# A change to a kernel

A Trainium2 kernel in raw Bass. Each change is traced through the code before it is run; then its result is given, and at the end why.

## The inputs

From the reference program:

~~~python
D_MODEL = 1024
BATCH = 1
SEQ = 1024
DEPTH = 1
DEC_BATCH = 8
DEC_SEQ = 16
PAST_LEN = 256
CHUNK = 64
Q_BLOCK = 128
RET_HEADS = 8
RET_HD = 64
FOX_HEADS = 8
FOX_HD = 64
D_RET = RET_HEADS * RET_HD
D_FOX = FOX_HEADS * FOX_HD
D_MIX = D_RET + D_FOX
IN_COLS = 4 * D_RET + 3 * D_FOX + FOX_HEADS
SPLITS = [D_RET, 2 * D_RET, 3 * D_RET, 4 * D_RET, 4 * D_RET + D_FOX, 4 * D_RET + 2 * D_FOX, 4 * D_RET + 3 * D_FOX]
ROPE_BASE = 10000.0
N_KEYS = 128
N_EXPERTS = N_KEYS * N_KEYS
PEER_HEADS = 8
PEER_DKEY = 256
PEER_HALF = PEER_DKEY // 2
PEER_TOPK = 16
PEER_BLOCK = 128
EPS = 1e-6
kernel_name = 'retention_fox_peer_streaming_step'
F32 = jnp.float32
_drawn_inputs = setup_inputs
def setup_inputs(seed: int = 0) -> dict:
    key = jax.random.key(seed)
    ks = jax.random.split(key, 20)
    nrm = jax.random.normal
    return {
        'x_prompt': nrm(ks[0], (BATCH, SEQ, D_MODEL), F32),
        'x_sample': nrm(ks[1], (DEC_BATCH, DEC_SEQ, D_MODEL), F32),
        'cache_fox_k': nrm(ks[2], (DEPTH, DEC_BATCH, PAST_LEN, FOX_HEADS, FOX_HD), F32),
        'cache_fox_v': nrm(ks[3], (DEPTH, DEC_BATCH, PAST_LEN, FOX_HEADS, FOX_HD), F32),
        'cache_fox_logf': jax.nn.log_sigmoid(2.0 + nrm(ks[4], (DEPTH, DEC_BATCH, PAST_LEN, FOX_HEADS), F32)),
        'state_ret': 0.5 * nrm(ks[5], (DEPTH, DEC_BATCH, RET_HEADS, RET_HD, RET_HD), F32),
        'norm1_g': 1.0 + 0.02 * nrm(ks[6], (DEPTH, D_MODEL), F32),
        'w_in': nrm(ks[7], (DEPTH, D_MODEL, IN_COLS), F32) * (D_MODEL ** -0.5),
        'b_f': 2.0 + 0.5 * nrm(ks[8], (DEPTH, FOX_HEADS), F32),
        'fox_qn_g': 1.0 + 0.02 * nrm(ks[9], (DEPTH, FOX_HEADS, FOX_HD), F32),
        'fox_kn_g': 1.0 + 0.02 * nrm(ks[10], (DEPTH, FOX_HEADS, FOX_HD), F32),
        'ret_out_g': 1.0 + 0.02 * nrm(ks[11], (DEPTH, RET_HEADS, RET_HD), F32),
        'fox_out_g': 1.0 + 0.02 * nrm(ks[12], (DEPTH, FOX_HEADS, FOX_HD), F32),
        'w_out': nrm(ks[13], (DEPTH, D_MIX, D_MODEL), F32) * (D_MIX ** -0.5),
        'norm2_g': 1.0 + 0.02 * nrm(ks[14], (DEPTH, D_MODEL), F32),
        'peer_wq': nrm(ks[15], (DEPTH, D_MODEL, PEER_HEADS * PEER_DKEY), F32) * (D_MODEL ** -0.5),
        'peer_keys': nrm(ks[16], (DEPTH, 2, PEER_HEADS, N_KEYS, PEER_HALF), F32) * (PEER_HALF ** -0.5),
        'peer_u': nrm(ks[17], (DEPTH, N_EXPERTS, D_MODEL), F32) * (D_MODEL ** -0.5),
        'peer_v': nrm(ks[18], (DEPTH, N_EXPERTS, D_MODEL), F32) * (PEER_HEADS ** -0.5),
    }
def setup_inputs(seed=0):
    import zlib
    import numpy as np
    out = dict(_drawn_inputs(seed))
    spreads = {}
    factors = {'fox_qn_g': 3.387,
     'fox_kn_g': 2.723,
     'ret_out_g': 12.222,
     'fox_out_g': 7.645,
     'norm2_g': 7.889}
    for name, (base, spread) in spreads.items():
        noise = np.random.default_rng([zlib.crc32(name.encode()), seed]).standard_normal(out[name].shape)
        drawn = base * np.exp(spread * noise) if base else spread * noise
        out[name] = __import__('jax').numpy.asarray(drawn.astype(out[name].dtype))
    for name, factor in factors.items():
        out[name] = (out[name] * factor).astype(out[name].dtype)
    return out
~~~

## The kernel

This version passes the check below. Parts that the changes do not touch are left out, as marked.

~~~python
import math
import numpy as np
import concourse.bass as bass
from concourse import mybir
from contextlib import ExitStack
F32 = mybir.dt.float32
BF16 = mybir.dt.bfloat16
U32 = mybir.dt.uint32
I32 = mybir.dt.int32
ALU = mybir.AluOpType
ACT = mybir.ActivationFunctionType
AX = mybir.AxisListType
P = 128
D = 1024
KC = D // P
NP_TOK, NB, NS, PAST = 1024, 8, 16, 256
TILES = (NP_TOK + NB * NS) // P
PT = NP_TOK // P
ST = PT
NH, HD = 8, 64
GW = NH * HD
# ... lines 22 to 24 left out
TOPK, NKEY, PH = 16, 128, 8
GELU_C = 2.0 * math.sqrt(2.0 / math.pi)
def emit(nc, a):
    ctx = ExitStack()
    with ctx:
        def sb(name, shape, dt=F32):
            return ctx.enter_context(nc.sbuf_tensor(name, shape, dt))
        def flat(name, n):
            return sb(name, [P, n])
        Hreg = flat("Hreg", KC * P * TILES)
        Wreg = flat("Wreg", 2 * KC * GW)
        Rreg = flat("Rreg", 4 * TILES * GW)
        mixo = sb("mixo", [P, TILES, 2 * GW])
        Xreg = flat("Xreg", 4384)
# ... lines 39 to 45 left out
        ident = sb("ident", [P, P])
# ... lines 47 to 66 left out
        small = sb("small", [P, 64])
        def bc(ap, shape):
            return ap.to_broadcast(shape)
# ... lines 70 to 81 left out
                def sem(name):
                    used.append(nc.alloc_semaphore(f"{name}_{len(phases)}"))
                    return used[-1]
# ... lines 85 to 180 left out
        RQ, RK, RV, RG, FQ, FK, FV = range(7)
        def projection(groups):
            def body(block, sem, ps):
# ... lines 184 to 296 left out
                def _(act):
# ... lines 298 to 314 left out
                    for n, (g, t) in enumerate(steps):
# ... lines 316 to 326 left out
                        if g == RG:
# ... lines 328 to 334 left out
                            nc.scalar.activation(tmp[:, 2 + m % 2, :], z[n % 3][:, :], ACT.Exp,
                                                 scale=-1.0).then_inc(gate_exp, 1)
# ... lines 337 to 347 left out
                def _(pool):
                    steps_done = 0
                    for m, n in enumerate(normed):
# ... lines 351 to 357 left out
                        ins = nc.gpsimd.tensor_tensor(small[:, 32 + o:40 + o], small[:, 16 + o:24 + o],
# ... lines 359 to 367 left out
                def _(dve):
                    count = [0]
                    def link(ins):
                        count[0] += 1
                        ins.then_inc(link_sem, 1)
                        dve.wait_ge(link_sem, count[0])
# ... lines 374 to 382 left out
                    for n, (g, t) in enumerate(steps):
                        zn = z[n % 3][:, :]
                        kind = 0 if t < PT else 1
                        if g in (RQ, RK):
# ... lines 387 to 402 left out
                            if g == RQ:
                                if m >= 2:
                                    dve.wait_ge(tr_done, m - 1)
                                dst = tmp[:, 6 + m % 2, :]
                            else:
                                dst = kn[:, t, :]
# ... lines 409 to 412 left out
                        if g in (RG, FQ, FK):
# ... lines 414 to 430 left out
                            else:
# ... lines 432 to 437 left out
                                if g == FQ:
                                    if mt >= 2:
                                        dve.wait_ge(tr_done, mt - 1)
                                    dst = tmp[:, 6 + mt % 2, :]
                                else:
                                    dst = kn[:, t, :]
# ... lines 444 to 446 left out
        def phase_retention(block, sem, ps):
# ... lines 448 to 466 left out
            def _(sp):
# ... lines 468 to 482 left out
            def _(pe):
# ... lines 484 to 544 left out
            def _(dve):
                count = [0]
                def link(ins):
                    count[0] += 1
                    ins.then_inc(link_sem, 1)
                    dve.wait_ge(link_sem, count[0])
# ... lines 551 to 587 left out
            def _(act):
# ... lines 589 to 599 left out
        def phase_fox(block, sem, ps):
# ... lines 601 to 641 left out
            def _(sp):
# ... lines 643 to 659 left out
            def _(pe):
                def decay_rows(m):
                    h, half = m // 2, m % 2
# ... lines 663 to 785 left out
            def _(act):
                def rows(m):
                    act.wait_ge(cb_mm, m + 1)
                    h, half = m // 2, m % 2
# ... lines 790 to 795 left out
                for n in range(NSTEP + 2):
# ... lines 797 to 803 left out
                    if n < NSTEP:
# ... lines 805 to 808 left out
                        nc.scalar.activation(pr[:, n % 2, 0:w], sN[:, n % 2, 0:w], ACT.Exp, bias=mn[:, n % 4, 0:1],
                                             scale=-1.0, accum_out=mn[:, n % 4, 1:2]).then_inc(exp_done, 1)
# ... lines 811 to 817 left out
                def sample_exp(b):
# ... lines 819 to 821 left out
                    nc.scalar.activation(pn, S2[b % 2], ACT.Exp, bias=mn[:, 0, 0:1], scale=-1.0,
                                         accum_out=mn[:, 0, 1:2]).then_inc(sexp, 1)
# ... lines 824 to 838 left out
            def _(pool):
# ... lines 840 to 842 left out
            def _(dve):
# ... lines 844 to 847 left out
                nc.vector.tensor_tensor_scan(out=cs, data0=ones[0:64, 0:272], data1=lfs,
                                             initial=0.0, op0=ALU.mult, op1=ALU.add).then_inc(cs_done, 1)
# ... lines 850 to 856 left out
                def finish_outputs(r, half):
                    dve.wait_ge(otr_mm, 2 * r + half + 1)
                    dve.wait_ge(rl_done, PT * (2 * r + 2))
                    c = GW + 2 * r * HD
                    nc.vector.tensor_tensor(
# ... lines 862 to 864 left out
                        ALU.mult).then_inc(ofin, 1)
                for n in range(NSTEP + 3):
                    if n < NSTEP:
# ... lines 868 to 873 left out
                        nc.vector.tensor_tensor_reduce(out=sN[:, n % 2, 0:w], in0=sp_[n % 2][:, 0:w],
                                                       in1=cB[:, h % 2, 0:w], scale=1.0, scalar=3e38,
                                                       op0=ALU.add, op1=ALU.min,
                                                       accum_out=mn[:, n % 4, 0:1]).then_inc(ttr_done, 1)
# ... lines 878 to 900 left out
                def sample_softmax(b):
# ... lines 902 to 904 left out
                    nc.vector.reciprocal(mn[:, 0, 2:3], mn[:, 0, 1:2]).then_inc(srl, 1)
# ... lines 906 to 908 left out
                    nc.vector.tensor_scalar(pns, pn, mn[:, 0, 2:3], None, ALU.mult).then_inc(spn, 1)
# ... lines 910 to 919 left out
        wout = Wreg[:, :].rearrange("p (k c) -> p k c", k=KC)
        NSEG = 2 * PH
# ... lines 922 to 943 stand in the diff
            fidx = Xreg[:, X0 + 512:X0 + 768].rearrange("p (s n) -> p s n", s=NSEG)
            cval = Xreg[:, X0 + 768:X0 + 896].rearrange("p (h n) -> p h n", h=PH)
            ci = Xreg[:, X0 + 896:X0 + 1024].bitcast(U32).rearrange("p (h n) -> p h n", h=PH)
            cia = Xreg[:, X0 + 1024:X0 + 1152].bitcast(U32)
            cif = Xreg[:, X0 + 1152:X0 + 1408].rearrange("p (a n) -> p a n", a=2)
            idxf = cif[:, 0, :]
            sel = Xreg[:, X0 + 1408:X0 + 1664].rearrange("p (a n) -> p a n", a=2)
# ... lines 951 to 960 stand in the diff
            yp = ps("yp", [P, D])
# ... lines 962 to 966 left out
            xn = [mixo[:, t, :] for t in range(TILES)]
# ... lines 968 to 970 left out
            w_in, x_in, wq_in = [sem(f"w_in{k}") for k in range(KC)], [sem("x_in0"), sem("x_in1")], sem("wq_in")
            sq_done, ss_done, rs_done, mix_done = sem("sq_done"), sem("ss_done"), sem("rs_done"), sem("mix_done")
            t_mm, ev_a, ev_v, y_mm, x1_done = sem("t_mm"), sem("ev_a"), sem("ev_v"), sem("y_mm"), sem("x1_done")
# ... lines 974 to 995 stand in the diff
                    sp.dma_start(wout[:, k, :], a["w_out"][0, k * P:(k + 1) * P, :]).then_inc(w_in[k], 16)
                for t in range(2):
                    sp.dma_start(xt[t], a["x_prompt"][0, t * P:(t + 1) * P, :]).then_inc(x_in[t], 16)
                sp.dma_start(grow[:, :], a["norm2_g"].partition_broadcast(P)
                             .rearrange("p a c -> p (a c)")).then_inc(g2_in, 16)
# ... lines 1001 to 1006 stand in the diff
                    sp.wait_ge(xn_done, t + 1)
                    sp.dma_start(a["xn"][t], xn[t]).then_inc(xn_out[t % 2], 16)
                    if t + 2 < TILES:
                        sp.wait_ge(x1_out[t % 2], 16 * (t // 2 + 1))
                        src = a["x_prompt"][0, (t + 2) * P:(t + 3) * P, :] if t + 2 < PT else \
                            a["x_sample"].rearrange("b t d -> (b t) d")
                        sp.dma_start(xt[t % 2], src).then_inc(x_in[t % 2], 16)
# ... lines 1014 to 1030 stand in the diff
                            a["y_prompt"][0, (t - 1) * P:t * P, :]
                        sp.dma_start(dst, xb).then_inc(out_done, 16)
                        sp.wait_ge(out_done, 16 * t)
                        if t < TILES:
# ... lines 1035 to 1063 stand in the diff
                        rsqrt(small[:, 60:61], small[:, 58:59], small[:, 56:57], 1.0 / D, nhalf[:, 0:1], xrs)
                    for m in (2 * t, 2 * t + 1):
                        if m < TILES:
                            o = 8 * (m % 2)
                            pool.wait_ge(ss_done, m + 1)
                            rsqrt(small[:, 32 + o:40 + o], small[:, 16 + o:24 + o], small[:, o:o + 8], 1.0 / HD,
                                  nhalf[:, :], rs_done)
# ... lines 1071 to 1086 stand in the diff
                    act.wait_ge(R["xt_mm"], t + 1)
                    nc.scalar.copy(xT[:, 0:4, :], tp[:, 0:4, :])
                    nc.scalar.copy(xT[:, 4:8, :], tp[:, 4:8, :]).then_inc(R["xt_ev"], 1)
                def copy_q(t, b):
                    act.wait_ge(R["q_mm"], 4 * t + b + 1)
                    nc.scalar.copy(qsb[:, b % 2, :], qflat[b % 2]).then_inc(R["q_cp"], 1)
                def evacuate_q(t, b):
                    act.wait_ge(R["qt_mm"], 4 * t + b + 1)
                    nc.scalar.copy(qTs[:, 4 * b:4 * b + 4, :], spp[b % 2][:, :, :]).then_inc(R["q_ev"], 1)
                def move_q(t, part):
                    for f, b in QUERY_STEPS[part]:
                        (copy_q if f == "q" else evacuate_q)(t, b)
                def evacuate_s(t, b):
                    act.wait_ge(R["s_mm"], 4 * t + b + 1)
                    nc.scalar.copy(sc[:, 4 * b:4 * b + 4, :], spp[b][:, :, :]).then_inc(R["s_ev"], 1)
# ... lines 1102 to 1125 stand in the diff
                        act.wait_ge(xrs, t)
                    nc.scalar.activation(xn[t], xt[t % 2], ACT.Square, accum_out=small[:, 56:57]).then_inc(xsq, 1)
                for t in range(TILES + 2):
                    if 1 <= t <= TILES:
                        act.wait_ge(t_mm, t)
                        nc.scalar.copy(mT[t - 1][:, 0:4, :], tp[:, 0:4, :]).then_inc(ev_a, 1)
# ... lines 1132 to 1142 left out
                    for m in (2 * t, 2 * t + 1):
                        if m < TILES:
# ... lines 1145 to 1191 stand in the diff
                        pe.wait_ge(R["q_ev"], 4 * t + b - 1)
                    for i in range(4):
                        last = nc.tensor.transpose(spp[b % 2][:, i, :], qsb[:, b % 2, i * P:(i + 1) * P], ident[:, :])
# ... lines 1195 to 1201 stand in the diff
                        for i in range(4):
                            s = 4 * b + i
# ... lines 1204 to 1229 stand in the diff
                        pe.wait_ge(ev_a, t)
                        pe.wait_ge(ev_v, t)
# ... lines 1232 to 1235 left out
                for t in range(TILES):
                    pe.wait_ge(ev_a, t + 1)
                    pe.wait_ge(ev_v, t + 1)
                    if t == ROUTE0:
                        pe.wait_ge(xn_done, 1)
                        turn_x(0, xn[0])
                        pe.wait_ge(R["xt_ev"], 1)
                    if t + 1 < TILES:
                        turn_mix(t + 1)
                    if t == ROUTE0 + 1:
                        pe.wait_ge(wq_in, 16 * (KC + 1))
# ... lines 1247 to 1250 left out
                        pe.wait_ge(R["s_ev"], 4)
                    if t >= 2:
                        pe.wait_ge(x1_done, t - 1)
                    for c in range(2):
                        for k in range(KC):
                            if t == 0 and c == 0:
                                pe.wait_ge(w_in[k], 16)
                            last = nc.tensor.matmul(oy[t % 2][c], mT[t][:, k, :], wout[:, k, 512 * c:512 * c + 512],
# ... lines 1259 to 1317 stand in the diff
                def rlink(ins):
                    rcount[0] += 1
                    ins.then_inc(R["rlink"], 1)
                    dve.wait_ge(R["rlink"], rcount[0])
                def route(t):
                    cand2 = sc2.rearrange("p (h a) n -> p h (a n)", a=2)
                    dve.wait_ge(R["s_ev"], 4 * t + 4)
# ... lines 1325 to 1375 left out
                    for h in range(PH):
                        last = nc.vector.max_index(ci[:, h, 8:16], cval[:, h, 8:16], cand2[:, h, :])
                        if h in (2, 5):
                            yield
# ... lines 1380 to 1385 stand in the diff
                    rlink(nc.vector.tensor_scalar(cia, cflat, 15, None, ALU.bitwise_and))
                    rlink(nc.vector.tensor_copy(cif[:, 1, :], cia))
# ... lines 1388 to 1391 left out
                    for half in range(2):
# ... lines 1393 to 1395 left out
                        rlink(nc.vector.tensor_tensor(oh4, oh4, bc(f4[:, :, half, :].unsqueeze(2),
                                                                   [P, PH, TOPK, TOPK]), ALU.mult))
# ... lines 1398 to 1417 stand in the diff
                    o = 8 * (t % 2)
                    dve.wait_ge(sq_done, t + 1)
                    nc.vector.tensor_reduce(small[:, o:o + 8], heads(sq), AX.X, ALU.add).then_inc(ss_done, 1)
                    dve.wait_ge(rs_done, t + 1)
                    nc.vector.tensor_tensor(heads(mixo[:, t, GW:]), heads(mixo[:, t, GW:]),
                                            bc(small[:, 32 + o:40 + o].unsqueeze(2), [P, NH, HD]),
                                            ALU.mult).then_inc(vlink, 1)
                    dve.wait_ge(vlink, t + 1)
                    nc.vector.tensor_tensor(mixo[:, t, GW:], mixo[:, t, GW:], gain_fox[:, :],
                                            ALU.mult).then_inc(mix_done, 1)
                first = route(0)
                for t in range(TILES + 2):
                    if 1 <= t <= TILES:
                        dve.wait_ge(t_mm, t)
                        nc.vector.tensor_copy(mT[t - 1][:, 4:8, :], tp[:, 4:8, :]).then_inc(ev_v, 1)
                    if t >= 2:
# ... lines 1434 to 1443 left out
                        nc.vector.scalar_tensor_tensor(out=xn[m], in0=xt[m % 2], scalar=small[:, 60:61],
                                                       in1=grow[:, :], op0=ALU.mult, op1=ALU.mult).then_inc(xn_done, 1)
# ... lines 1446 to 1450 left out
                            next(first, None)
                dve.wait_ge(xn_done, TILES)
# ... lines 1453 to 1474 stand in the diff
        program(phase_retention)
        program(projection([RG, FQ, FK, FV]))
# ... lines 1477 to 1479 left out
def shape_constants():
# ... lines 1481 to 1508 left out
    return {
        "c_ident": np.eye(P, dtype=f),
        "c_causal": causal.astype(f), "c_masks": np.concatenate([maskq, maskn], axis=1).astype(f),
         "c_cos": np.cos(ang).astype(f),
        "c_nsin": (-np.sin(ang)).astype(f), "c_psin": np.sin(ang).astype(f),
# ... lines 1514 to 1523 stand in the diff
         ("new_fox_k_s", (1, NB, NS, NH, HD)), ("new_fox_v_s", (1, NB, NS, NH, HD)),
         ("new_fox_logf_s", (1, NB, NS, NH)), ("new_state_ret_s", (1, NB, NH, HD, HD))]
def kernel(**inputs):
# ... lines 1527 to 1529 left out
    data = {n: np.ascontiguousarray(inputs[n]) for n in _DIRECT}
    data["cache_lf_t"] = np.ascontiguousarray(
        np.asarray(inputs["cache_fox_logf"])[0].transpose(0, 2, 1).reshape(NB * NH, PAST))
    data["keys_t"] = np.ascontiguousarray(
# ... lines 1534 to 1539 stand in the diff
        arrays[f"in_{name}"] = v
        a[name] = nc.dram_tensor(f"in_{name}", v.shape, mybir.dt.from_np(v.dtype), kind="ExternalInput").ap()
    for name, shape in _OUTS:
        a[name] = nc.dram_tensor(f"out_{name}", shape, F32, kind="ExternalOutput").ap()
    a["xn"] = nc.dram_tensor("xn_scratch", (TILES, P, D), F32, kind="Internal").ap()
    a["x1"] = nc.dram_tensor("x1_scratch", (TILES, P, D), F32, kind="Internal").ap()
# ... lines 1546 to 1548 left out
~~~

## The check

Each version is built for the chip and then run in the instruction-level simulator with its race detector on. The run must end, and the outputs must be finite and agree with the reference within bounds. A version can fail by a data race, a semaphore race, a deadlock, NaN or inf, wrong values, a read of memory that it has not written, or a refusal by the build. The simulator fills memory that was never written with NaN and refuses most reads of bytes that still belong to an earlier tile.

## Change 1, to the kernel above

~~~diff
--- before.py
+++ after.py
@@ -922,22 +922,18 @@
         wq = Rreg[:, 0:KC * 2048].rearrange("p (k c) -> p k c", k=KC)
         keysT = Rreg[:, 16384:18432].rearrange("p (s n) -> p s n", s=NSEG)
         def phase_peer(block, sem, ps):
-            NU = NV = 8
-            VQ = NV // 4
-            NW = 16
-            xcur = [Hreg[:, i * D:(i + 1) * D] for i in range(2)]
-            xb = Hreg[:, 3 * D:4 * D]
-            idxV = Hreg[:, 2 * D:2 * D + 3 * P].bitcast(I32).rearrange("p (a n) -> p a n", a=3)
-            wT = Hreg[:, 2 * D + 3 * P:2 * D + 4 * P]
+            NR = 8
+            xrep = Hreg[:, 0:4 * D].rearrange("p (j d) -> p j d", j=4)
             xT = Hreg[:, 4096:5120].rearrange("p (k n) -> p k n", k=KC)
             qTs = Hreg[:, 5120:7168].rearrange("p (s n) -> p s n", s=NSEG)
             sc = Hreg[:, 7168:9216].rearrange("p (s n) -> p s n", s=NSEG)
             sc2 = qTs
             mflat = mixo[:, :, :].rearrange("p t c -> p (t c)")
-            vb = mflat[:, 0:NV * D].rearrange("p (s d) -> p s d", s=NV)
-            ub = Wreg[:, 0:NU * D].rearrange("p (s d) -> p s d", s=NU)
-            idxU = Xreg[:, 0:2 * P].bitcast(I32)
-            gate2 = Xreg[:, 2 * P:4 * P]
+            xb = mflat[:, 8 * D:9 * D]
+            ring = [Wreg[:, 2 * i * D:2 * (i + 1) * D] for i in range(4)] + [mflat[:, 2 * i * D:2 * (i + 1) * D]
+                                                                             for i in range(4)]
+            idxH = Xreg[:, 0:2 * P].bitcast(I32).rearrange("p (a k j) -> p a k j", a=2, j=4)
+            gateH = Xreg[:, 2 * P:4 * P].rearrange("p (a k j) -> p a k j", a=2, j=4)
             X0 = 4 * P
             vals = Xreg[:, X0:X0 + 256].rearrange("p (s n) -> p s n", s=NSEG)
             idx = Xreg[:, X0 + 256:X0 + 512].bitcast(U32).rearrange("p (s n) -> p s n", s=NSEG)
@@ -951,10 +947,13 @@
             ef = Xreg[:, X0 + 1664:X0 + 1792].rearrange("p (h n) -> p h n", h=PH)
             ssum = Xreg[:, X0 + 1792:X0 + 1808]
             cand = Xreg[:, X0 + 1808:X0 + 3856].rearrange("p (h n) -> p h n", h=PH)
-            wz = sb("wz", [P, 32 * NW + 32])
+            xns = cand.rearrange("p h n -> p (h n)")[:, 1024:2048]
+            strips = sb("strips", [P, 2, 4, 32])
             dots = sb("dots", [P, 2, P])
             diag = sb("diag", [P, 4, P])
-            g1, g2, gx, gw = (diag[:, i, :] for i in range(4))
+            gel = sb("gel", [P, 2, 4, 4])
+            gate = sb("gate", [P, P])
+            e32 = sb("e32", [P, 32])
             tp = ps("btp", [P, 8, P])
             qp = [ps(f"qp{i}", [P, 4, P]) for i in range(2)]
             spp = [ps(f"spp{i}", [P, 4, P]) for i in range(2)] + qp
@@ -974,22 +973,18 @@
             pstep, vlink, g2_in = sem("pstep"), sem("vlink"), sem("g2_in")
             xsq, xrs, xn_done = sem("xsq"), sem("xrs"), sem("xn_done")
             x1_out, xn_out = [sem("x1_out0"), sem("x1_out1")], [sem("xn_out0"), sem("xn_out1")]
-            u_in = [sem(f"u_in{i}") for i in range(NU)]
-            v_in = [sem(f"v_in{i}") for i in range(VQ)]
-            u_used, v_used, wz_zero, wz_set = sem("u_used"), sem("v_used"), sem("wz_zero"), sem("wz_set")
-            gel1, gel2, gw_done, elink = (sem(x) for x in ("gel1", "gel2", "gw_done", "elink"))
-            wt_mm, wt_ev, it_mm, iv_done, iu_done = (sem(x) for x in ("wt_mm", "wt_ev", "it_mm", "iv_done", "iu_done"))
+            uv_in = [sem(f"uv_in{i}") for i in range(NR)]
+            dot_done, uv_free, strip_done = sem("dot_done"), sem("uv_free"), sem("strip_done")
+            gel1, gel2, elink = sem("gel1"), sem("gel2"), sem("elink")
+            e32_in, sel_done, gate_done, moved = sem("e32_in"), sem("sel_done"), sem("gate_done"), sem("moved")
+            g_moved, xr_in = sem("g_moved"), sem("xr_in")
             y_out, xb_in, out_done = sem("y_out"), sem("xb_in"), sem("out_done")
             names = ("xn_in", "xt_mm", "xt_ev", "q_mm", "q_cp", "qt_mm", "q_ev", "s_mm", "s_ev",
                      "csub", "gexp", "rlink")
             R = {n: sem("r_" + n) for n in names}
             ROUTE0 = 2
-            RLINKS, ELINKS = 22, 6
-            u_tab, v_tab = a["peer_u"][0], a["peer_v"][0]
-            def by_slot(ap):
-                return ap.rearrange("p (c j) -> p j c", j=4)
-            def by_token(ap):
-                return ap.rearrange("p (j c) -> p j c", j=4)
+            ROUTE_S, GATE_K = 52, 28
+            uv_tab = a["peer_uv"]
             @block.sync
             def _(sp):
                 for k in range(KC):
@@ -1001,6 +996,7 @@
                 for k in range(KC):
                     sp.dma_start(wq[:, k, :], a["peer_wq"][0, k * P:(k + 1) * P, :]).then_inc(wq_in, 16)
                 sp.dma_start(keysT, a["keys_t"]).then_inc(wq_in, 16)
+                sp.dma_start(e32[:, :], a["c_e32"]).then_inc(e32_in, 16)
                 for t in range(TILES):
                     sp.wait_ge(x1_done, t + 1)
                     sp.dma_start(a["x1"][t], xt[t % 2]).then_inc(x1_out[t % 2], 16)
@@ -1014,17 +1010,20 @@
                     if t == 0:
                         sp.wait_ge(xn_out[0], 16)
                         sp.wait_ge(x1_out[0], 16)
-                        sp.dma_start(xcur[0], a["xn"][0]).then_inc(R["xn_in"], 16)
-                        sp.dma_start(xb, a["x1"][0]).then_inc(xb_in, 16)
                 for i in range(2):
                     sp.wait_ge(xn_out[i], 16 * (5 - i))
                     sp.wait_ge(x1_out[i], 16 * (5 - i))
+                sp.dma_start(xb, a["x1"][0]).then_inc(xb_in, 16)
                 for t in range(TILES + 1):
+                    if t < TILES:
+                        if t >= 1:
+                            sp.wait_ge(dot_done, t * P)
+                        for b in range(4):
+                            sp.dma_start(xrep[32 * b:32 * b + 32], a["xn"][t].rearrange("(j i) d -> i j d", j=4)
+                                         ).then_inc(xr_in, 16)
                     if t + 1 < TILES:
-                        if t >= 1:
-                            sp.wait_ge(u_used, t * P)
-                            sp.wait_ge(R["xt_mm"], t)
-                        sp.dma_start(xcur[(t + 1) % 2], a["xn"][t + 1]).then_inc(R["xn_in"], 16)
+                        sp.wait_ge(sel_done, t + 1)
+                        sp.dma_start(xns, a["xn"][t + 1]).then_inc(R["xn_in"], 16)
                     if t >= 1:
                         sp.wait_ge(y_out, t)
                         dst = a["y_sample"].rearrange("b t d -> (b t) d") if t - 1 == ST else \
@@ -1035,29 +1034,20 @@
                             sp.dma_start(xb, a["x1"][t]).then_inc(xb_in, 16)
             @block.gpsimd
             def _(pool):
-                def gather_u(t, s):
+                def gather(t, s):
                     n = t * P + s
-                    if n >= NU:
-                        pool.wait_ge(u_used, n - NU + 1)
+                    if n >= NR and n % 4 == 0:
+                        pool.wait_ge(uv_free, n // 4 - 1)
                     nc.gpsimd.indirect_dma_start(
-                        ub[:, n % NU, :], None, u_tab,
-                        bass.IndirectOffsetOnAxis(ap=idxU[:, (t % 2) * P + s:(t % 2) * P + s + 1], axis=0)
-                    ).then_inc(u_in[n % NU], 16)
-                def gather_v(t, s):
-                    n = t * P + s
-                    if n >= NV and n % 4 == 0:
-                        pool.wait_ge(v_used, n // 4 - VQ + 1)
-                    nc.gpsimd.indirect_dma_start(
-                        vb[:, n % NV, :], None, v_tab,
-                        bass.IndirectOffsetOnAxis(ap=idxV[:, t % 3, s:s + 1], axis=0)
-                    ).then_inc(v_in[n // 4 % VQ], 16)
+                        ring[n % NR], None, uv_tab,
+                        bass.IndirectOffsetOnAxis(ap=idxH[:, t % 2, s // 4, s % 4:s % 4 + 1], axis=0)
+                    ).then_inc(uv_in[n % NR], 16)
                 steps_done = [0]
                 def rsqrt(out, tmp, ssq, scale, half, done):
                     nc.gpsimd.tensor_scalar(tmp, ssq, scale, EPS, ALU.mult, ALU.add).then_inc(pstep, 1)
                     steps_done[0] += 1
                     pool.wait_ge(pstep, steps_done[0])
                     nc.gpsimd.tensor_tensor(out, tmp, half, ALU.pow).then_inc(done, 1)
-                nc.gpsimd.memset(wz[:, :], 0.0).then_inc(wz_zero, 1)
                 for t in range(TILES + 2):
                     if t >= 2:
                         pool.wait_ge(xsq, t - 1)
@@ -1071,16 +1061,10 @@
                 pool.wait_ge(y_mm, TILES)
                 for i in range(2):
                     pool.wait_ge(xn_out[i], 16 * (5 - i))
-                for t in range(TILES + 1):
-                    if t < TILES:
-                        pool.wait_ge(iu_done, t + 1)
-                    if t >= 1:
-                        pool.wait_ge(iv_done, t)
+                for t in range(TILES):
+                    pool.wait_ge(moved, 16 * (t + 1))
                     for s in range(P):
-                        if t < TILES:
-                            gather_u(t, s)
-                        if t >= 1:
-                            gather_v(t - 1, s)
+                        gather(t, s)
             @block.scalar
             def _(act):
                 def evacuate_x(t):
@@ -1102,24 +1086,16 @@
                 def gate_exp(t):
                     act.wait_ge(R["csub"], t + 1)
                     nc.scalar.activation(ef, ef, ACT.Exp).then_inc(R["gexp"], 1)
-                def turned_numbers(t):
-                    act.wait_ge(it_mm, t + 1)
-                    nc.scalar.copy(by_slot(idxV[:, t % 3, :]), by_token(tp[:, 0, :])).then_inc(iv_done, 1)
-                def gelu_exp(t):
-                    act.wait_ge(gel1, t + 1)
-                    nc.scalar.activation(g2, g1, ACT.Exp, scale=-1.0).then_inc(gel2, 1)
-                def turned_weights(t):
-                    act.wait_ge(wt_mm, t + 1)
-                    if t >= 1:
-                        act.wait_ge(wz_set, 16 * t)
-                    nc.scalar.copy(by_slot(wT), by_token(tp[:, 4, :])).then_inc(wt_ev, 1)
-                    act.wait_ge(wt_ev, t + 1)
-                def set_weights(t, k):
-                    n = 16 * t + k
-                    if n >= 2:
-                        act.wait_ge(v_used, 2 * n - 2)
-                    o = 31 + 32 * 8 * (k % 2)
-                    nc.scalar.copy(wz[:, o:o + 32 * 8:32], wT[:, 8 * k:8 * k + 8]).then_inc(wz_set, 1)
+                def move_blocks(t, done, src, dst, sem_moved):
+                    act.wait_ge(done, t + 1)
+                    for b in range(4):
+                        for j in range(4):
+                            nc.scalar.copy(dst[32 * b:32 * b + 32, t % 2, :, j],
+                                           src[32 * j:32 * j + 32, 32 * b:32 * b + 32]).then_inc(sem_moved, 1)
+                def gelu_tanh(t, k):
+                    n = 32 * t + k
+                    act.wait_ge(gel1, n + 1)
+                    nc.scalar.activation(gel[:, n % 2, 2, :], gel[:, n % 2, 1, :], ACT.Tanh).then_inc(gel2, 1)
                 def square(t):
                     act.wait_ge(x1_done, t + 1)
                     if t >= 1:
@@ -1145,47 +1121,46 @@
                             if m >= 1:
                                 act.wait_ge(ss_done, m)
                             nc.scalar.activation(sq, mixo[:, m, GW:], ACT.Square).then_inc(sq_done, 1)
-                act.wait_ge(x1_out[1], 16 * 4)
-                turned_numbers(0)
-                act.wait_ge(wz_zero, 1)
-                for t in range(TILES + 1):
-                    for s in range(P):
+                move_blocks(0, sel_done, idxf, idxH, moved)
+                move_blocks(0, gate_done, gate, gateH, g_moved)
+                for t in range(TILES):
+                    for k in range(32):
                         if t < TILES - 1:
-                            if s == 6:
+                            if k == 1:
                                 evacuate_x(t + 1)
-                            elif s == 22:
-                                move_q(t + 1, 0)
-                            elif s == 38:
-                                move_q(t + 1, 1)
-                            elif s == 54:
+                            elif k in (4, 6, 8, 10):
+                                copy_q(t + 1, (k - 4) // 2)
+                            elif k in (5, 7, 9, 11):
+                                evacuate_q(t + 1, (k - 5) // 2)
+                            elif k == 12:
                                 for b in range(4):
                                     evacuate_s(t + 1, b)
-                            elif s == 126:
+                            elif k == GATE_K - 1:
                                 gate_exp(t + 1)
-                        if t >= 1 and s % 8 == 0:
-                            set_weights(t - 1, s // 8)
-                    if t < TILES - 1:
-                        turned_numbers(t + 1)
-                    if t < TILES:
-                        gelu_exp(t)
-                        turned_weights(t)
+                            elif k == GATE_K:
+                                move_blocks(t + 1, sel_done, idxf, idxH, moved)
+                            elif k == GATE_K + 1:
+                                move_blocks(t + 1, gate_done, gate, gateH, g_moved)
+                        gelu_tanh(t, k)
             @block.tensor
             def _(pe):
                 def turn_x(t, src):
                     for k in range(KC):
                         last = nc.tensor.transpose(tp[:, k, :], src[:, k * P:(k + 1) * P], ident[:, :])
                     last.then_inc(R["xt_mm"], 1)
-                def query(t, b):
-                    if b == 0:
+                def query(t, b, half):
+                    if b == 0 and half == 0:
                         pe.wait_ge(R["xt_ev"], t + 1)
-                    if b >= 2:
-                        pe.wait_ge(R["q_cp"], 4 * t + b - 1)
-                    elif t >= 1:
-                        pe.wait_ge(R["s_ev"], 4 * t)
-                    for k in range(KC):
+                    if half == 0:
+                        if b >= 2:
+                            pe.wait_ge(R["q_cp"], 4 * t + b - 1)
+                        elif t >= 1:
+                            pe.wait_ge(R["s_ev"], 4 * t)
+                    for k in range(4 * half, 4 * half + 4):
                         last = nc.tensor.matmul(qflat[b % 2], xT[:, k, :], wq[:, k, 512 * b:512 * b + 512],
                                                 start=(k == 0), stop=(k == KC - 1))
-                    last.then_inc(R["q_mm"], 1)
+                    if half:
+                        last.then_inc(R["q_mm"], 1)
                 def turn_q(t, b):
                     pe.wait_ge(R["q_cp"], 4 * t + b + 1)
                     if b >= 2:
@@ -1195,7 +1170,11 @@
                     last.then_inc(R["qt_mm"], 1)
                 def queries(t, part):
                     for f, b in QUERY_STEPS[part]:
-                        (query if f == "q" else turn_q)(t, b)
+                        if f == "q":
+                            query(t, b, 0)
+                            query(t, b, 1)
+                        else:
+                            turn_q(t, b)
                 def key_scores(t):
                     pe.wait_ge(R["q_ev"], 4 * t + 4)
                     for b in range(4):
@@ -1204,26 +1183,18 @@
                             last = nc.tensor.matmul(spp[b][:, i, :], qTs[:, s, :], keysT[:, s, :],
                                                     start=True, stop=True)
                         last.then_inc(R["s_mm"], 1)
-                def turn_numbers(t):
-                    pe.wait_ge(iu_done, t + 1)
-                    nc.tensor.transpose(tp[:, 0, :], idxf, ident[:, :]).then_inc(it_mm, 1)
-                def turn_weights(t):
-                    pe.wait_ge(gw_done, t + 1)
-                    nc.tensor.transpose(tp[:, 4, :], gw, ident[:, :]).then_inc(wt_mm, 1)
-                def add_v(t, q):
-                    n = 32 * t + q
-                    if q == 0 and t >= 1:
+                def add_v(t, k):
+                    n = 32 * t + k
+                    if k == 0 and t >= 1:
                         pe.wait_ge(y_out, t)
-                    pe.wait_ge(v_in[n % VQ], 64 * (n // VQ + 1))
-                    if q % 2 == 0:
-                        pe.wait_ge(wz_set, 16 * t + q // 2 + 1)
+                    pe.wait_ge(strip_done, n + 1)
                     for c in range(2):
                         for j in range(4):
-                            o = 31 - q + 32 * ((4 * q + j) % NW)
-                            last = nc.tensor.matmul(yp[32 * j:32 * j + 32, 512 * c:512 * c + 512], wz[:, o:o + 32],
-                                                    vb[:, (4 * n + j) % NV, 512 * c:512 * c + 512],
-                                                    start=(q == 0), stop=(q == 31))
-                    last.then_inc(v_used, 1)
+                            last = nc.tensor.matmul(yp[32 * j:32 * j + 32, 512 * c:512 * c + 512],
+                                                    strips[:, n % 2, j, :],
+                                                    ring[(4 * n + j) % NR][:, D + 512 * c:D + 512 * c + 512],
+                                                    start=(k == 0), stop=(k == 31))
+                    last.then_inc(uv_free, 1)
                 def turn_mix(t):
                     pe.wait_ge(mix_done, t + 1)
                     if t >= 1:
@@ -1259,59 +1230,55 @@
                                                     start=(k == 0), stop=(k == KC - 1))
                     last.then_inc(y_mm, 1)
                 pe.wait_ge(x1_done, TILES)
-                turn_numbers(0)
-                for t in range(TILES + 1):
-                    for s in range(P):
+                for t in range(TILES):
+                    for k in range(32):
                         if t < TILES - 1:
-                            if s == 4:
-                                pe.wait_ge(R["xn_in"], 16 * t + 32)
-                                pe.wait_ge(iv_done, t + 1)
-                                if t >= 1:
-                                    pe.wait_ge(wt_ev, t)
-                                turn_x(t + 1, xcur[(t + 1) % 2])
-                            elif s == 20:
-                                queries(t + 1, 0)
-                            elif s == 36:
-                                queries(t + 1, 1)
-                            elif s == 52:
+                            if k == 1:
+                                pe.wait_ge(R["xn_in"], 16 * t + 16)
+                                turn_x(t + 1, xns)
+                            elif 3 <= k <= 10:
+                                query(t + 1, (k - 3) // 2, (k - 3) % 2)
+                            if k in (5, 7, 9, 11):
+                                turn_q(t + 1, (k - 5) // 2)
+                            if k == 12:
                                 key_scores(t + 1)
-                        if t >= 1 and s % 4 == 3:
-                            add_v(t - 1, s // 4)
-                    if t < TILES - 1:
-                        turn_numbers(t + 1)
-                    if t < TILES:
-                        turn_weights(t)
+                        add_v(t, k)
             @block.vector
             def _(dve):
                 def dot(t, s):
                     n = t * P + s
-                    dve.wait_ge(u_in[n % NU], 16 * (n // NU) + 16)
-                    nc.vector.scalar_tensor_tensor(out=ub[:, n % NU, :], in0=ub[:, n % NU, :], scalar=1.0,
-                                                   in1=xcur[t % 2], op0=ALU.mult, op1=ALU.mult,
-                                                   accum_out=dots[:, t % 2, s:s + 1]).then_inc(u_used, 1)
+                    dve.wait_ge(uv_in[n % NR], 16 * (n // NR) + 16)
+                    row = ring[n % NR][:, 0:D]
+                    nc.vector.scalar_tensor_tensor(out=row, in0=row, scalar=1.0, in1=xrep[:, s % 4, :],
+                                                   op0=ALU.mult, op1=ALU.mult,
+                                                   accum_out=dots[:, t % 2, s:s + 1]).then_inc(dot_done, 1)
                 links = [0]
                 def link(ins):
                     links[0] += 1
                     ins.then_inc(elink, 1)
                     dve.wait_ge(elink, links[0])
-                def gelu_in(t):
-                    x = dots[:, t % 2, :]
-                    dve.wait_ge(u_used, (t + 1) * P)
-                    link(nc.vector.scalar_tensor_tensor(out=g1, in0=x, scalar=GELU_C * 0.044715, in1=x,
+                def weigh(t, k):
+                    n = 32 * t + k
+                    x = dots[:, t % 2, 4 * k:4 * k + 4]
+                    g = gel[:, n % 2]
+                    dve.wait_ge(dot_done, 4 * n + 4)
+                    link(nc.vector.scalar_tensor_tensor(out=g[:, 0, :], in0=x, scalar=0.5 * GELU_C * 0.044715, in1=x,
                                                         op0=ALU.mult, op1=ALU.mult))
-                    link(nc.vector.scalar_tensor_tensor(out=g1, in0=g1, scalar=GELU_C, in1=x,
+                    nc.vector.scalar_tensor_tensor(out=g[:, 1, :], in0=g[:, 0, :], scalar=0.5 * GELU_C, in1=x,
+                                                   op0=ALU.add, op1=ALU.mult).then_inc(gel1, 1)
+                    if k == 0:
+                        dve.wait_ge(g_moved, 16 * (t + 1))
+                    link(nc.vector.scalar_tensor_tensor(out=g[:, 3, :], in0=x, scalar=0.5, in1=gateH[:, t % 2, k, :],
+                                                        op0=ALU.mult, op1=ALU.mult))
+                    dve.wait_ge(gel2, n + 1)
+                    link(nc.vector.scalar_tensor_tensor(out=g[:, 0, :], in0=g[:, 2, :], scalar=1.0, in1=g[:, 3, :],
                                                         op0=ALU.add, op1=ALU.mult))
-                    nc.vector.tensor_scalar_max(g1, g1, -80.0).then_inc(gel1, 1)
-                    link(nc.vector.tensor_tensor(gx, x, gate2[:, (t % 2) * P:(t % 2) * P + P], ALU.mult))
-                def gelu_out(t):
-                    dve.wait_ge(gel2, t + 1)
-                    link(nc.vector.tensor_scalar_add(g1, g2, 1.0))
-                    link(nc.vector.reciprocal(g2, g1))
-                    if t >= 1:
-                        dve.wait_ge(wt_mm, t)
-                    nc.vector.tensor_tensor(gw, g2, gx, ALU.mult).then_inc(gw_done, 1)
+                    if n >= 2:
+                        dve.wait_ge(uv_free, n - 1)
+                    nc.vector.tensor_tensor(strips[:, n % 2], bc(e32[:, :].unsqueeze(1), [P, 4, 32]),
+                                            bc(g[:, 0, :].unsqueeze(2), [P, 4, 32]), ALU.mult).then_inc(strip_done, 1)
                 def finish(t):
-                    dve.wait_ge(v_used, 32 * (t + 1))
+                    dve.wait_ge(uv_free, 32 * (t + 1))
                     dve.wait_ge(xb_in, 16 * t + 16)
                     nc.vector.tensor_tensor(xb, yp[:, :], xb, ALU.add).then_inc(y_out, 1)
                 rcount = [0]
@@ -1380,6 +1347,8 @@
                     rlink(last)
                     yield
                     cflat = ci.rearrange("p h n -> p (h n)")
+                    if t >= 1:
+                        dve.wait_ge(moved, 16 * t)
                     rlink(nc.vector.tensor_scalar(cia, cflat, 4, None, ALU.logical_shift_right))
                     rlink(nc.vector.tensor_copy(cif[:, 0, :], cia))
                     yield
@@ -1398,20 +1367,19 @@
                         yield
                         rlink(nc.vector.tensor_reduce(sel[:, half, :], oh, AX.X, ALU.add))
                         yield
-                    if t >= 1:
-                        dve.wait_ge(it_mm, t)
-                    rlink(nc.vector.scalar_tensor_tensor(out=idxf, in0=sel[:, 0, :], scalar=float(NKEY),
-                                                         in1=sel[:, 1, :], op0=ALU.mult, op1=ALU.add))
-                    nc.vector.tensor_copy(idxU[:, (t % 2) * P:(t % 2) * P + P], idxf).then_inc(iu_done, 1)
+                    nc.vector.scalar_tensor_tensor(out=idxf, in0=sel[:, 0, :], scalar=float(NKEY),
+                                                   in1=sel[:, 1, :], op0=ALU.mult, op1=ALU.add).then_inc(sel_done, 1)
                     nc.vector.tensor_tensor(ef, cval, bc(cval[:, :, 0:1], [P, PH, TOPK]), ALU.subtract
                                             ).then_inc(R["csub"], 1)
-                    yield
+                def gates(t):
                     dve.wait_ge(R["gexp"], t + 1)
                     rlink(nc.vector.tensor_reduce(ssum[:, 0:8], ef, AX.X, ALU.add))
                     rlink(nc.vector.reciprocal(small[:, 48:56], ssum[:, 0:8]))
-                    rlink(nc.vector.tensor_tensor(
-                        gate2[:, (t % 2) * P:(t % 2) * P + P].rearrange("p (h n) -> p h n", h=PH),
-                        ef, bc(small[:, 48:56].unsqueeze(2), [P, PH, TOPK]), ALU.mult))
+                    if t >= 1:
+                        dve.wait_ge(g_moved, 16 * t)
+                    nc.vector.tensor_tensor(gate[:, :].rearrange("p (h n) -> p h n", h=PH), ef,
+                                            bc(small[:, 48:56].unsqueeze(2), [P, PH, TOPK]),
+                                            ALU.mult).then_inc(gate_done, 1)
                 def heads(ap):
                     return ap.rearrange("p (h d) -> p h d", h=NH)
                 def normalise(t):
@@ -1453,22 +1421,23 @@
                 dve.wait_ge(x1_out[0], 16 * 5)
                 for _ in first:
                     pass
+                gates(0)
+                dve.wait_ge(e32_in, 16)
                 for t in range(TILES):
-                    dve.wait_ge(R["xn_in"], 16 * t + 16)
+                    dve.wait_ge(xr_in, 64 * (t + 1))
                     coming = route(t + 1) if t + 1 < TILES else iter(())
                     for s in range(P):
                         dot(t, s)
-                        if s == 1 and t >= 1:
-                            gelu_out(t - 1)
-                        if s == 4 and t >= 2:
-                            finish(t - 2)
-                        if s >= 68:
+                        if s % 4 == 3:
+                            weigh(t, s // 4)
+                        if s >= ROUTE_S and (s % 4 < 3 or s % 8 == 3):
                             next(coming, None)
-                    for _ in coming:
-                        pass
-                    gelu_in(t)
-                gelu_out(TILES - 1)
-                finish(TILES - 2)
+                        if s == 4 and t >= 1:
+                            finish(t - 1)
+                        if t + 1 < TILES and s == 4 * GATE_K + 1:
+                            for _ in coming:
+                                pass
+                            gates(t + 1)
                 finish(TILES - 1)
         program(phase_norm)
         program(projection([RQ, RK, RV]))
@@ -1514,10 +1483,11 @@
         "c_dec": np.ascontiguousarray(dec.transpose(2, 0, 1, 3)).astype(f), "c_sdec": sdec.astype(f),
         "c_bind": (n[:, None] // NS == np.arange(NB)[None, :]).astype(f),
         "c_iota": np.broadcast_to(np.arange(TOPK, dtype=f), (P, TOPK)).copy(),
+        "c_e32": (n[:, None] % 32 == np.arange(32)[None, :]).astype(f),
         "c_e8": e8.astype(f), "c_e64": e64.astype(f),
     }
 _DIRECT = ["x_prompt", "x_sample", "cache_fox_k", "cache_fox_v", "state_ret", "norm1_g", "w_in", "b_f", "fox_qn_g",
-           "fox_kn_g", "ret_out_g", "fox_out_g", "w_out", "norm2_g", "peer_wq", "peer_u", "peer_v"]
+           "fox_kn_g", "ret_out_g", "fox_out_g", "w_out", "norm2_g", "peer_wq"]
 _OUTS = [("y_prompt", (1, NP_TOK, D)), ("y_sample", (NB, NS, D)),
          ("new_fox_k_p", (1, 1, NP_TOK, NH, HD)), ("new_fox_v_p", (1, 1, NP_TOK, NH, HD)),
          ("new_fox_logf_p", (1, 1, NP_TOK, NH)), ("new_state_ret_p", (1, 1, NH, HD, HD)),
@@ -1534,6 +1504,7 @@
         np.asarray(inputs["peer_keys"])[0].transpose(3, 1, 0, 2).reshape(P, 2 * PH, NKEY))
     data["c_wff"] = np.ascontiguousarray(
         np.asarray(inputs["w_in"])[0, :, 7 * GW:].reshape(KC, P, NH).transpose(1, 0, 2))
+    data["peer_uv"] = np.concatenate([np.asarray(inputs["peer_u"])[0], np.asarray(inputs["peer_v"])[0]], axis=1)
     data.update(shape_constants())
     arrays, a = {}, {}
     for name, v in data.items():
~~~

### Trace

1. The diff, hunk by hunk.
   - Layout: `xrep` takes Hreg 0:4096, `xb` takes mixo tile 8, and `ring` is 8 slots of 2·D over Wreg and mixo tiles 0..7. `idxH` and `gateH` take Xreg 0:512, `xns` takes the upper half of `cand`. `strips`, `gel`, `gate`, `e32` are new and `wz` goes.
   - Semaphores: `uv_in[8]`, `dot_done`, `uv_free`, `strip_done`, `sel_done`, `gate_done`, `moved`, `g_moved`, `xr_in`, `e32_in` replace the u/v/wz/turn set.
   - SP: loads `e32`, then `xrep`, `xns`, `xb` per tile.
   - Pool: one gather of a 2048-wide row per slot, and no memset.
   - ACT: `move_blocks`, `gelu_tanh`, finer query evacuation.
   - PE: queries in halves, `add_v` in the current tile, no weight or number transposes.
   - DVE: `weigh` every four dots, `gates` split out of `route`.
   - Host: `c_e32` and `peer_uv`; the output list is unchanged.

2. Does the new token mapping give the right sum? `move_blocks` sets dst[32b+i, k, j] = src[32j+i, 32b+k]. Partition 32b+i at step s=4k+j therefore holds an expert of token 32j+i. `xrep[32b:32b+32]` loaded by "(j i) d -> i j d" puts token 32j+i at [32b+i, j], and `dot` uses `xrep[:, s % 4, :]`. The strip is e32·w, so output column c sums p with p%32==c and lands on `yp[32*j:32*j+32]`, token 32j+c. The four b and 32 k cover all 128 experts. The mapping agrees.

3. The gelu constants: g0 = a·0.044715·x², g1 = (g0+a)·x with a = 0.5·GELU_C = sqrt(2/pi). Then (tanh+1)·(0.5·x·gate). This is the tanh gelu. `gel[:, n%2]` is [P,4,4] and every index fits. The integer write from an fp32 ScalarE copy has the form the old `turned_numbers` had.

4. Ring reuse. n=8: `pool.wait_ge(uv_free, n // 4 - 1)` is 1, so group 0 (slots 0..3) has been multiplied. n=12 waits for 2, n=1148 (the last group) for 286, which covers slots 1140..1143. `uv_free` follows `strip_done`, which follows `dot_done`, so the in-place U product is over too. `uv_in[n%8]` is waited at 16·(n//8)+16, and the next increment on that semaphore needs `uv_free` first; only one gather per semaphore is in flight.

5. Who held those bytes before? Wreg 0:8192 was `wout`; `pool.wait_ge(y_mm, TILES)` follows its last matmul. mixo held `xn`; pool waits on both `xn_out` totals (80, 64). PE read `xn[0]` in `turn_x(0, xn[0])` before the last y matmul. `xb` on tile 8 is loaded by SP after the same waits. `xrep` follows all `x1_out` and `xn_out` waits; the placement of `xt` is left out, but those waits outlast its uses.

6. `idxH` and `gateH`. `move_blocks(t+1)` at tile t, k=28 overwrites the half used in tile t-1. ACT has passed `gelu_tanh(t, 27)`, hence DVE finished all dots of t-1, each after its gather's `uv_in`. `gateH` reads are linked, so the same chain orders them. `idxf` is rewritten by `route(t)` only after `dve.wait_ge(moved, 16 * t)`, and `gate` only after `g_moved` 16·t. That closes both directions.

7. `xns` within `cand`. SP loads it after `sel_done` t+1, issued when the linked reads of `cand` in `route(t)` are past. The next `route` writes `cand` after `s_ev`, which follows `turn_x` through queries and scores. The load for t+2 waits `sel_done` t+2, later still. `xn_in` reaches 16(t+1) at trip t, as PE expects.

8. Strips and `yp`. A strip slot is rewritten after `uv_free` n-1, so group n-2 is done. Each j is one quadrant and each c one bank of `yp`, so `start=(k == 0)` clears only its own region; the Trainium skill's PSUM page gives the zero region as bank times written quadrants. Transposes and queries between the groups go to `tp`, `spp`, `qp`. `finish(t-1)` reads after `uv_free` 32t, and `add_v(t,0)` waits `y_out` t: no bank conflict.

9. Query pipeline at tile t: halves at k=3..10, `turn_q` at 5, 7, 9, 11, ACT copies at 4, 6, 8, 10 and evacuations at 5, 7, 9, 11. `query(2,0)` at k=7 needs `q_cp` for b=0 (ACT k=4). `turn_q(2)` at k=9 needs the copy at k=8 and the evacuation at k=5. Scores at k=12 need the evacuation at k=11. Each wait points to an earlier k, or to an instruction before `add_v` in the same k.

10. Could SP or the tile border lock? At trip t SP waits `dot_done` 128t, loads `xrep`, then `xns`, then waits `y_out` t. `finish(t-1)` sits at s=4 and needs only `xrep` and an `xb` loaded one trip earlier. PE reaches k=1 after `add_v(t,0)`, which needs that `finish`; `weigh(t,1)` at s=7 comes after it. At s=4 only `weigh(t,0)` precedes, and it needs nothing of tile t's `add_v`. It moves on.

11. Could `gate_exp` lock? ACT runs `gate_exp(t+1)` at k=27 before `gelu_tanh(t,27)`, and `weigh(t,27)` at s=111 needs that tanh. So `csub` of `route(t+1)` must come by s=110. Calls of `next` for s=52..110: 59 steps, 14 of them with s%4==3, 7 of those kept, so 52 calls. The generator therefore must have at most 51 yields. Lines 1325 to 1375 are left out, so the total is not printed; the printed yields are a handful. The final drain at s=113 comes too late to help. The removed yield after `csub` lowers the total. The spacing rule looks fitted to a known count, but no printed line closes it.

12. `gates(t+1)` at s=113 needs `gexp`, done at ACT k=27. ACT's move of the gate at k=29 comes before tanh 29, which `weigh` asks for at s=119, after s=113. The order holds. `gate_exp(0)` is not in the printed lines, yet the old drained generator waited for it, so it is in unchanged code.

13. Same-engine hazards: `dots` is read after `dot_done` 4n+4, `g0`, `g3` are linked, `g1` goes to ACT by `gel1`, and `e32` is waited by `e32_in`. `xr_in` gains 64 per tile from four DMAs, and the next four start only after the dots. Space: 256+32+128+32=448 words replace `wz`'s 544, so SBUF shrinks. ScalarE copies start at multiples of 32 partitions.

14. Weighing: the mapping, ring, aliases and bank use close. The riskiest new access is the ring overwrite, closed by `pool.wait_ge(uv_free, n // 4 - 1)`. What stays open is the yield count against 52 calls, which would show as a deadlock in tile 0. The printed lines show no fault, so a pass is the forecast.

Verdict before the run: it passes the check (chance of passing: 77 in 100).

### Result

The version passed the check. It also gave the right result on a Trainium2 chip.

## Why change 1 passed

A near version failed with a data race:

~~~text
RaceCondition: Single-core race (core 0)
READ(gel) without proper synchronization with prior op WRITE(gel) which is DVE instruction #833, but this READ is only synchronized with DVE instructions through #832.
Prior Instruction I-14740 : DVE TensorScalarPtr wait:S[g_moved_6]>=16 out=[dt.float32@gel_set+12:[[32, 128], [1, 4]]] in=[dt.float32@dots_set:[[256, 128], [1, 4]], 0.5, dt.float32@Xreg_set+256:[[4384, 128], [1, 4]]] op0=AluOpType.mult reverse0=False op1=AluOpType.mult reverse1=False apply_transpose=False is_tensor_scalar_addr=False is_scalar_tensor_tensor=True is_tensor_tensor_scan=False negate_second_output=False 
[cut]
~~~

From that version to this one (the hunks that bear on the fault; 8 others are left out):

~~~diff
--- before.py
+++ after.py
@@ -1261,6 +1269,6 @@
                     if k == 0:
                         dve.wait_ge(g_moved, 16 * (t + 1))
-                    nc.vector.scalar_tensor_tensor(out=g[:, 3, :], in0=x, scalar=0.5, in1=gateH[:, t % 2, k, :],
-                                                   op0=ALU.mult, op1=ALU.mult)
+                    link(nc.vector.scalar_tensor_tensor(out=g[:, 3, :], in0=x, scalar=0.5, in1=gateH[:, t % 2, k, :],
+                                                        op0=ALU.mult, op1=ALU.mult))
                     dve.wait_ge(gel2, n + 1)
                     link(nc.vector.scalar_tensor_tensor(out=g[:, 0, :], in0=g[:, 2, :], scalar=1.0, in1=g[:, 3, :],
~~~

The easiest place to break is the short same-engine chain in `weigh`: `g[:, 3, :]` is written and the next Vector instruction reads it as `in1`. The wait between, `dve.wait_ge(gel2, n + 1)`, does not cover that write. ACT raises `gel2` after `gel1`, which comes from `g[:, 1, :]`, issued before `g[:, 3, :]`. What closes it is `link(...)` around the product: it increments `elink`, and DVE waits for that count before going on.

The near version had the same product without `link`. Its message names instruction #833, waiting on `g_moved_6` at 16 and writing `gel_set+12`, which is `g[:, 3, :]` for n = 0; the read was ordered only through #832. The reader's instruction is cut off, but in the printed code the only reader of `g[:, 3, :]` is the next `scalar_tensor_tensor`, which takes it as `in1`.

The deciding rule comes from the Trainium skill's VectorE page: the DRAIN does not make a same-engine read after write safe without a semaphore. The message applies the same rule. No chip run of the near version is shown. The version here passed both the simulator and a chip.

The trace in hindsight. The forecast was right. Step 13 decided it, with "`g0`, `g3` are linked" and "`g1` goes to ACT by `gel1`"; it gave one clause to the place where the near version failed. One step is too narrow: step 10 says that `finish(t-1)` "needs only `xrep` and an `xb`", but its first wait is `uv_free` at 32t, which step 8 names. `add_v(t-1, 31)` raises that count before PE waits on `y_out` t, so the conclusion that nothing locks there stands. The recounts agree: 52 calls of `next`, `uv_free` 286 at n=1148, 448 words against 544. Step 11 rested on left-out lines for the yield count; the completed run settles that `csub` arrives in time. Step 7 also leans on left-out lines for the accesses to `cand`, without saying so; the race-free run settles that in the simulator. Step 12 inferred the unseen `gate_exp(0)`, and the run's completion confirms it.

To carry over. When a change adds a chain of small Vector instructions, check for each operand that a wait or an explicit drain before its reader covers that operand's own writer: by counting it or a later compute instruction of the same engine, or by counting another engine's answer to one of these. A wait on another engine's answer to an earlier instruction does not cover a write issued in between.
